# A change to a kernel

A Trainium2 kernel in raw Bass. Each change is traced through the code before it is run; then its result is given, and at the end why.

## The inputs

From the reference program:

~~~python
D_MODEL = 1024
BATCH = 1
SEQ = 256
DEPTH = 2
CHUNK = 64
D_CONV = D_MODEL // 4
CONV_WIDTH = 31
SB_HEAD_DIM = 64
D_SB = D_MODEL // 2
N_SB_HEADS = D_SB // SB_HEAD_DIM
RET_HEAD_DIM = 64
D_RET = D_MODEL // 4
N_RET_HEADS = D_RET // RET_HEAD_DIM
D_MIX = D_CONV + D_SB + D_RET
D_IN_PROJ = 2 * D_CONV + 3 * D_SB + 4 * D_RET
D_FF = ((8 * D_MODEL // 3 + 127) // 128) * 128
Q_BLOCK = 128
ROPE_BASE = 10000.0
EPS = 1e-6
GRID_W = 64
CTX_LEN = 256
N_HEADS = 8
Q_LORA = 384
KV_LORA = 256
QK_NOPE = 64
QK_ROPE = 32
V_HEAD = 64
ATTN_SCALE = (QK_NOPE + QK_ROPE) ** -0.5
HY_WIDTH = 512
HY_EMB = 17
HY_FILTER_HIDDEN = 64
HY_DECAY_MIN = -math.log(1e-2) / 1.5
HY_DECAY_MAX = -math.log(1e-2) / 0.3
D_FF_2 = 2816
N_EXPERTS = 8
TOP_K = 2
N_DENSE = (DEPTH + 1) // 2
N_MOE = DEPTH // 2
KV_START = Q_LORA
HY_START = KV_START + KV_LORA + QK_ROPE
GATE_START = HY_START + 3 * HY_WIDTH
IN_COLS = GATE_START + 2 * D_MODEL
_drawn_inputs = setup_inputs
def setup_inputs(seed=0):
    out = dict(first_inputs(seed))
    for name, value in second_inputs(seed + 1).items():
        if name != "x":
            out[name + "_2"] = value
    return out
def setup_inputs(seed=0):
    import zlib
    import numpy as np
    out = dict(_drawn_inputs(seed))
    spreads = {}
    factors = {'ffn1_norm': 2.791,
     'conv_ln_g': 4.416,
     'conv_ln_b': 5.982,
     'ret_norm_g': 5.092,
     'ffn2_norm': 4.08,
     'ctx_2': 3.856,
     'norm1_g_2': 3.638,
     'norm2_g_2': 4.852,
     'q_norm_g_2': 8.0,
     'kv_norm_g_2': 8.0,
     'w_uk_2': 2.801,
     'hy_short_b_2': 4.221,
     'hy_b1_2': 8.0,
     'hy_b2_2': 5.566,
     'hy_freq_2': 8.0,
     'hy_decay_2': 4.145,
     'final_g_2': 2.843}
    for name, (base, spread) in spreads.items():
        noise = np.random.default_rng([zlib.crc32(name.encode()), seed]).standard_normal(out[name].shape)
        drawn = base * np.exp(spread * noise) if base else spread * noise
        out[name] = __import__('jax').numpy.asarray(drawn.astype(out[name].dtype))
    for name, factor in factors.items():
        out[name] = (out[name] * factor).astype(out[name].dtype)
    return out
~~~

## The kernel

This version passes the check below. Parts that the changes do not touch are left out, as marked.

~~~python
from contextlib import ExitStack
import math
import concourse.bass as bass
from concourse import mybir
import numpy as np
F32 = mybir.dt.float32
F32R = mybir.dt.float32r
ALU = mybir.AluOpType
ACT = mybir.ActivationFunctionType
AX = mybir.AxisListType
T = 256
D = 1024
KT = D // 128
FF = 2816
# ... lines 15 to 26 left out
MODS = 13
# ... lines 28 to 32 left out
PI_BELOW = 3.1415925
# ... lines 34 to 63 left out
    def next(self, k):
        self.seen[k] += 1
        return self.base[k] + self.seen[k]
# ... lines 67 to 82 left out
def program(nc, A, out):
    with ExitStack() as ctx:
        def sb(name, shape, dt=F32):
            return ctx.enter_context(nc.sbuf_tensor(name, shape, dt))
        def sem(name):
            return ctx.enter_context(nc.semaphore(name))
# ... lines 89 to 92 left out
        S = sb("scratch", [128, 6144])
# ... lines 94 to 97 left out
        TT = sb("TT", [128, KT, T])
# ... lines 99 to 101 left out
        G = nc.alloc_sbuf_tensor_at("gscratch", [128, 2 * KT * T], F32, offset=g_at)
# ... lines 103 to 125 left out
        ones = sb("ones", [128, 128])
# ... lines 127 to 145 left out
        small = sb("small", [128, 64])
# ... lines 147 to 158 left out
        VP = M[:, 32 * 256:32 * 256 + 2 * 288].rearrange("p (i n) -> p i n", i=2)
        CY = m(36, 2)
        U = m(0, 12)
# ... lines 162 to 168 stand in the diff
                                  "dve_to_act", "act_done", "dve_done", "dve_to_pool", "act_to_pool")}
        pe_to_act, pe_to_dve, act_to_pe, act_to_dve, dve_to_pe, dve_to_act, act_done, dve_done = (
            hs[n] for n in ("pe_to_act", "pe_to_dve", "act_to_pe", "act_to_dve", "dve_to_pe", "dve_to_act",
                            "act_done", "dve_done"))
        dve_to_pool, act_to_pool = hs["dve_to_pool"], hs["act_to_pool"]
        landed = [sem(f"landed{s}") for s in range(RAW)]
        weight_high = sem("weight_high")
        weight_split = sem("weight_split")
        weight_used = sem("weight_used")
        consts_in = sem("consts_in")
        vectors_in = sem("vectors_in")
        table_in = sem("table_in")
        stored = sem("stored")
        kept_in = sem("kept_in")
        kept_out = sem("kept_out")
# ... lines 184 to 189 stand in the diff
        z_ready, z_taken, soft, cum_in, cum_ready, cum_taken, w_ready, y_ready, y_high, y_split = (
            sem(n) for n in ("z_ready", "z_taken", "soft", "cum_in", "cum_ready", "cum_taken", "w_ready", "y_ready",
                             "y_high", "y_split"))
        rot_ready, rot_done, ret_ready, ret_decayed, ret_out, ret_y, means, centered, squares, variances = (
            sem(n) for n in ("rot_ready", "rot_done", "ret_ready", "ret_decayed", "ret_out", "ret_y", "means",
                             "centered", "squares", "variances"))
        dev_ready, conv_scaled, ret_scaled, tail_high, tail_split = (
            sem(n) for n in ("dev_ready", "conv_scaled", "ret_scaled", "tail_high", "tail_split"))
# ... lines 198 to 200 left out
        def ffn_units(wg, wu, u0, wd):
            us = []
            for kind, f in FFN:
                if kind == "down":
                    us.append((wd[f * 128:(f + 1) * 128, :].rearrange("p (k n) -> p k n", k=KT), KT, 128))
                else:
                    us.append(cols(wg if kind == "gate" else wu, (u0 if kind == "up" else 0) + f * 128, 128))
            return us
# ... lines 209 to 265 left out
        for inst, l, full in MIXES:
# ... lines 267 to 277 left out
        def bank(h):
            return W[:, h, :] if h < 4 else ACC[:, 2 * (h - 4):2 * (h - 4) + 2, :].rearrange("p a t -> p (a t)")
# ... lines 280 to 292 left out
        def mod_loads(u):
            return u // 16 * (2 if u % 16 % MODS < 16 - MODS else 1) + u % 16 // MODS + 1
        fc, fsn, fs0 = (S[:, i * 512:(i + 1) * 512].rearrange("p (a f) -> p a f", a=2) for i in range(3))
        fcn = S[:, 1536:1792].rearrange("p (a f) -> p a f", a=2)
        ginv = S[:, 1792:2816].rearrange("p (f t) -> p f t", f=4)
        KF = S[:, 2816:5376].rearrange("p (f n) -> p f n", f=5)
        w1s, w2s, zs = S[0:17, 5376:5440], S[0:64, 5440:5504], S[0:17, 5504:5760]
# ... lines 300 to 306 stand in the diff
        ENV = TT[:, :, :].rearrange("p (a s x) t -> p a s (x t)", a=2, s=2)
        ZT = G[:, 0:1024].rearrange("p (a n) -> p a n", a=2)
        TMP = G[:, 1024:2048].rearrange("p (a n) -> p a n", a=2)
        YF = G[:, 2048:4096].rearrange("p (f n) -> p f n", f=4)
        P2 = S[:, 2816:3840].rearrange("p (a n) -> p a n", a=2)
        PT2 = S[:, 3840:4864].rearrange("p (a n) -> p a n", a=2)
        ROT = S[:, 4864:5376].rearrange("p (a t) -> p a t", a=2)
        QROT = S[:, 2816:4864].rearrange("p (a b t) -> p a b t", a=4, b=2)
        Y = TT[:, 0:4, :].rearrange("p k t -> p (k t)")
# ... lines 316 to 322 stand in the diff
        LONG = [1024] * start["c0in"]
        for inst, l, full in MIXES:
            if inst == "c1":
# ... lines 326 to 332 left out
        TOKENS = 1024
# ... lines 334 to 364 left out
        def _(sp):
            def load(g, unit, i=None):
                src, kt, nn = unit
                item = 0 if i is None else i * FFU
                if g >= RAW:
                    sp.wait_ge(weight_used, g - RAW + 1 + item)
                s = g % RAW
                sp.dma_start(raw[:, s, 0:kt * nn].rearrange("p (k n) -> p k n", k=kt), src).then_inc(landed[s], 16)
            def stream(name, units, then={}):
                assert sizes[name] == len(units), name
                for n, unit in enumerate(units):
                    load(start[name] + n, unit)
                    if n in then:
                        mods(*then[n])
# ... lines 379 to 384 stand in the diff
                        sp.wait_ge(mod_used, 16 * group)
                    at = g * 2048 + c * 1024
                    sp.dma_start(mod_slot(u), A["w_mod_2"][l][k * 128:(k + 1) * 128, at:at + 1024]
                                 ).then_inc(mod_landed[u % 16 % MODS], 16)
            sp.dma_start(ident[:, :], A["k_ident"]).then_inc(vectors_in, 16)
            for i, name in enumerate(("x", "ctx_2")):
                sp.dma_start(S[:, TOKENS + i * 2048:TOKENS + (i + 1) * 2048].rearrange("p (a d) -> p a d", a=2),
                             A[name][0].rearrange("(a p) d -> p a d", p=128)).then_inc(vectors_in, 16)
            for dst, src in vectors[:HALF_V]:
                sp.dma_start(dst, src).then_inc(vectors_in, 16)
            for l in range(2):
                w1, w2 = A["ffn1_w_in"][l], A["ffn1_w_out"][l]
                stream(("ffn1", l), ffn_units(w1, w1, FF, w2),
                       {RAW - 1: (1, MODS, 16), 24: (2, 0, MODS)} if l else {24: (0, 0, MODS)})
# ... lines 399 to 405 stand in the diff
                    stream("ffx", units, {4: (4, 6, MODS), RAW - 1: (4, MODS, 16), 24: (5, 0, MODS)})
                    stream("ffc", units, {RAW - 1: (5, MODS, 16)})
                stream(inst + "in", in2_units(l, full), {RAW - 1: (3, MODS, 16)} if inst == "c0" else {})
                stream(inst + "qkv", qkv_units(l, full))
                if full:
                    stream(inst + "merge", merge_units(l), {12: (4, 0, 6)} if inst == "x0" else {})
                    stream(inst + "out", [cols(A["w_out_2"][l], n * 128, 128) for n in range(KT)])
            sp.wait_ge(plan_ready, 1)
# ... lines 414 to 420 left out
            n_items = sp.value_load(plan[0:1, 40:41], min_val=1, max_val=ITEMS)
            with sp.Fori(0, n_items) as i:
                units = expert(i)
                for n in range(RAW, FFU):
                    load(MOE + n, units[n], i)
# ... lines 426 to 432 stand in the diff
            def const(dst, src):
                pool.dma_start(dst, src).then_inc(consts_in, 16)
# ... lines 435 to 459 stand in the diff
            pool.wait_ge(stored, 32)
        @block.tensor
        def _(pe):
            heard = Heard("pe", hs)
            mm = nc.tensor.matmul
            def f32(o, a, b, start=True, stop=True):
                return mm(o, a, b, start=start, stop=stop, skip_group_check=True)
# ... lines 467 to 472 left out
            def linear(p, units, x, to, token_major=(), by_tile=False, group=None):
                N = len(units)
                for n, (kt, nn) in enumerate(units):
# ... lines 476 to 490 left out
                    last.then_inc(weight_used, 1)
                for n in range(max(N - 4, 0), N):
                    pe.wait_ge(hs[to(n) + "_to_pe"], heard.next(to(n) + "_to_pe"))
            def norm(kt=KT, squared=False, o=W[:, 0, 0:T]):
                for k in range(kt):
                    if not squared:
                        pe.wait_ge(act_to_pe, heard.next("act_to_pe"))
                    last = f32(o, ones[:, :], TT[:, k, :], k == 0, k == kt - 1)
                last.then_inc(pe_to_act, 1)
            def modulate(group, k0, k1, o):
                for k in range(k0, k1):
                    for c in range(2):
                        u = 16 * group + 2 * k + c
                        pe.wait_ge(mod_landed[u % 16 % MODS], 16 * mod_loads(u))
# ... lines 505 to 514 left out
            def ffn(name, group=None):
                p = start[name]
                for n, (kind, f) in enumerate(FFN):
# ... lines 518 to 529 left out
                    else:
# ... lines 531 to 534 left out
                        for k in range(KT):
                            if n == 0:
                                pe.wait_ge(dve_to_pe, heard.next("dve_to_pe"))
                            w = slice(k * 128, (k + 1) * 128)
                            mm(o, wh[:, w], HB[:, k, :], start=k == 0, stop=False, skip_group_check=True)
# ... lines 540 to 545 stand in the diff
                    pe.wait_ge(weight_split, p + n + 1)
                    return whi[:, (p + n) % SPLIT, :], wlo[:, (p + n) % RAW, :]
                def column(n):
# ... lines 549 to 556 left out
                    last.then_inc(weight_used, 1)
                def rows(n, kt, nn, k0):
# ... lines 559 to 565 left out
                    last.then_inc(weight_used, 1)
# ... lines 567 to 660 left out
                for n, k in enumerate(OUT_ORDER):
# ... lines 662 to 670 left out
                    last.then_inc(weight_used, 1)
            def attention(KN):
                nk = KN // 128
                for i in range(16 + 2):
                    if i < 16:
                        h, j = i // 2, i % 2
                        f32(W[:, i % 2, 0:KN], TT[0:96, h, j * 128:(j + 1) * 128], KTt[:, h, 0:KN]
                            ).then_inc(pe_to_dve, 1)
# ... lines 679 to 684 left out
                    if i >= 2:
                        pe.wait_ge(act_to_pe, heard.next("act_to_pe"))
                        h = (i - 2) // 2
                        for a in range(nk):
                            last = f32(ACC[0:64, 2 * (i % 2), 0:128], V2[:, a, h * 64:(h + 1) * 64],
# ... lines 690 to 725 stand in the diff
                                                   ident[:, :])
                last.then_inc(pe_to_act, 1)
                pe.wait_ge(act_to_pe, heard.next("act_to_pe"))
                for f in range(4):
                    for a in range(2):
                        last = f32(bank(4 + f), (fc, fsn)[f // 2][:, a, f % 2 * 128:f % 2 * 128 + 128], ZT[:, a, :],
                                   a == 0, a == 1)
                last.then_inc(pe_to_dve, 1)
                pe.wait_ge(dve_to_pe, heard.next("dve_to_pe"))
                for c in range(4):
                    for f in range(4):
                        last = f32(W[:, c, 0:T], YF[:, f, c * 128:(c + 1) * 128], ginv[:, f, :], f == 0, f == 3)
                last.then_inc(pe_to_dve, 1)
            def mix2(inst, full):
# ... lines 740 to 745 left out
                last.then_inc(pe_to_dve, 1)
# ... lines 747 to 755 left out
                if x:
                    for h in range(8):
                        last = f32(W[0:96, h // 2, h % 2 * T:h % 2 * T + T], perm96[:, :], TT[0:96, h, :])
# ... lines 759 to 765 stand in the diff
                pe.wait_ge(dve_to_pe, heard.next("dve_to_pe"))
                linear(start[inst + "out"], [(KT, 128)] * KT, lambda n: (Hhi, Hlo), lambda n: "act")
            def gather(tok):
# ... lines 769 to 773 left out
            def scatter(r):
# ... lines 775 to 779 left out
                last.then_inc(pe_to_dve, 1)
# ... lines 781 to 786 left out
            def item(i):
                pe.wait_ge(act_to_pe, heard.next("act_to_pe"))
                for n, (kind, g, j) in enumerate(ITEM):
                    parts = GROUPS[g] // 128
                    if kind == "down" and j == 0:
                        if g == NG - 1:
                            pe.wait_ge(act_to_pe, heard.next("act_to_pe"))
# ... lines 794 to 838 left out
            for k in range(KT):
                for a in range(2):
                    src = TOKENS + a * D + k * 128
# ... lines 842 to 847 left out
            for k in range(KT):
                for a in range(2):
                    src = TOKENS + 2048 + a * D + k * 128
# ... lines 851 to 888 left out
            for i, h in enumerate((Hhi, Hlo)):
                for a in range(2):
                    for k in range(KT):
                        at = a * D + k * 128
                        dst = W[:, at // 512, at % 512:at % 512 + 128] if i == 0 else ACC[:, at // T, at % T:at % T + 128]
# ... lines 894 to 929 left out
        def _(act):
            heard = Heard("act", hs)
            A_ = nc.scalar.activation
            def link(ins):
                ins.then_inc(act_done, 1)
                act.wait_ge(act_done, heard.next("act_done"))
            def tell(name):
                A_(small[0:1, 50:51], small[0:1, 51:52], ACT.Copy)
                act.drain().then_inc(hs[name], 1)
            done = [0]
            def upto(n, end=MOE):
                while done[0] < min(n, end):
                    g = done[0]
                    act.wait_ge(landed[g % RAW], 16 * (g // RAW + 1))
                    if g >= SPLIT:
                        act.wait_ge(weight_used, g - SPLIT + 1)
                    A_(whi[:, g % SPLIT, 0:LONG[g]], raw[:, g % RAW, 0:LONG[g]], ACT.Copy).then_inc(weight_high, 1)
                    done[0] += 1
            def linear(p, units, to, evac):
                for n in range(len(units)):
                    upto(p + n + 1 + LEAD)
                    if to(n) == "act":
                        act.wait_ge(weight_used, p + n + 1)
                        evac(n, W[:, n % 4, :]).then_inc(act_to_pe, 1)
            def norm(src, kt=KT, shift=None, dst=None, at=0, after="one", ahead=None, o=W[:, 0, 0:T]):
                if after == "one":
                    act.wait_ge(dve_to_act, heard.next("dve_to_act"))
                for k in range(kt if after != "squared" else 0):
                    if after == "tiles":
                        act.wait_ge(dve_to_act, heard.next("dve_to_act"))
                    A_(TT[:, k, :], src[:, k, :], ACT.Square).then_inc(act_to_pe, 1)
# ... lines 961 to 963 left out
                A_(R[:, :], o, ACT.Sqrt, bias=epsc, scale=1.0 / (kt * 128)).then_inc(act_to_dve, 1)
                if dst is not None:
                    for k in range(kt):
                        act.wait_ge(dve_to_act, heard.next("dve_to_act"))
                        A_(dst[:, at + k, :], TT[:, k, :], ACT.Identity,
                           bias=zeroc if shift is None else shift(k)).then_inc(act_to_dve, 1)
            def rows_out(group, o):
                act.wait_ge(mod_used, 16 * group + 16)
                A_(MR[:, :], o, ACT.Copy).then_inc(rows_ready, 1)
            def ffn(name):
                p, base, N, at = start[name], HALVES[name], FFU, AT
                def high(f):
                    act.wait_ge(dve_to_act, heard.next("dve_to_act"))
                    if f >= 2:
                        act.wait_ge(weight_used, p + at[("down", f - 2)] + 1)
                    A_(hhi[:, f % 2, 0:T], hd[:, f % 3, 0:T], ACT.Copy).then_inc(act_to_dve, 1)
                upto(p + SPLIT)
                for f in range(NF):
# ... lines 982 to 987 stand in the diff
                    upto(p + n + SPLIT + 1)
                high(NF - 1)
                upto(p + N + AHEAD - 1)
            def mix1(l):
                p = start["in", l]
                def evac(n):
                    b = W[:, n % 4, 0:T]
                    if n < 2:
                        return A_(CA[:, n, :], b, ACT.Copy)
# ... lines 997 to 1003 left out
                def take(i):
# ... lines 1005 to 1007 left out
                    A_(SE[:, four, :], ACC4[:, :, 0:384], ACT.Abs, scale=0.125).then_inc(z_taken, 1)
# ... lines 1009 to 1013 left out
                def weigh(i):
                    four = slice(4 * i, 4 * i + 4)
                    act.wait_ge(cum_taken, 2 * l + i + 1)
                    A_(SZ[:, four, :], SZ[:, four, :], ACT.Exp).then_inc(w_ready, 1)
                for n in range(IN1):
                    upto(p + n + 1 + LEAD)
                    if n == 22:
                        act.wait_ge(ret_out, l + 1)
                        A_(TT[:, 6:8, :], W[:, 2, :].rearrange("p (a t) -> p a t", a=2), ACT.Copy).then_inc(ret_y, 1)
# ... lines 1023 to 1026 left out
                    if n not in (16, 20, 21, 22):
# ... lines 1028 to 1030 left out
                        elif n == 23:
                            A_(V1[:, :, :], W[:, 0:2, :], ACT.Copy).then_inc(proj_out, 2)
# ... lines 1033 to 1042 left out
                A_(R[:, :], W[:, 3, 0:T], ACT.Sqrt, bias=epsc, scale=1.0 / 256).then_inc(dev_ready, 1)
                for i in range(2):
                    act.wait_ge(y_ready, 2 * l + i + 1)
                    A_(Ghi[:, 2 + 2 * i:4 + 2 * i, :], ACC[:, 4 * i:4 * i + 4:2, :], ACT.Copy).then_inc(y_high, 1)
# ... lines 1047 to 1050 left out
                A_(Ghi[:, 0:2, :], TT[:, 0:2, :], ACT.Copy).then_inc(tail_high, 1)
                act.wait_ge(ret_scaled, l + 1)
                A_(Ghi[:, 6:8, :], TT[:, 6:8, :], ACT.Copy).then_inc(tail_high, 1)
                upto(start["out", l] + KT + AHEAD - 1)
            def out_and_square(p, res):
                def evac(n, b):
                    act.wait_ge(dve_to_act, heard.next("dve_to_act"))
                    return A_(TT[:, n, :], res[:, n, :], ACT.Square)
                linear(p, [(KT, 128)] * KT, lambda n: "act", evac)
            def split_x(src, a, dst, b, n):
                A_(dst[:, b:b + n, :], src[:, a:a + n, :], ACT.Copy).then_inc(act_to_dve, 1)
            def attention(KN):
                for i in range(17):
                    if i < 16:
                        act.wait_ge(dve_to_act, heard.next("dve_to_act"))
                        c = i % 2 * 4
                        A_(P2[:, i % 2, 0:KN], W[:, i % 2, 0:KN], ACT.Exp, bias=small[:, c:c + 1], scale=SCALE,
                           accum_out=small[:, c + 1:c + 2]).then_inc(act_to_dve, 1)
# ... lines 1069 to 1097 stand in the diff
                t0 = T if x else 0
                norm(X if x else C, shift=lambda k: MOD[:, l, k, st:st + 1], dst=Hhi)
                if inst == "c0":
                    rows_out(3, W[:, 3, :])
                def evac_in(n, b):
                    return A_(PQ[:, n if full else n + 3, :], b[:, 0:T], ACT.Copy)
# ... lines 1104 to 1124 left out
                act.wait_ge(dve_to_act, heard.next("dve_to_act"))
# ... lines 1126 to 1246 left out
        def _(dve):
            heard = Heard("dve", hs)
            V = nc.vector
            def link(ins):
                ins.then_inc(dve_done, 1)
                dve.wait_ge(dve_done, heard.next("dve_done"))
            def tell(name):
                V.memset(small[0:1, 48:49], 0.0)
                dve.drain().then_inc(hs[name], 1)
            def settle():
                tell("dve_done")
                dve.wait_ge(dve_done, heard.next("dve_done"))
# ... lines 1259 to 1274 left out
            def norm(src, gain, kt=KT, shift=None, hi=None, lo=None, at=0, to=None, told=False, ahead=None):
# ... lines 1276 to 1281 left out
                def low(k):
                    dve.wait_ge(act_to_dve, heard.next("act_to_dve"))
                    V.scalar_tensor_tensor(lo[:, at + k, :], TT[:, k, :], 0.0 if shift is None else shift(k),
                                           hi[:, at + k, :].bitcast(F32), ALU.add, ALU.subtract).then_inc(dve_to_pe, 1)
                for k in range(kt):
                    ins = V.scalar_tensor_tensor((TT if to is None else to)[:, k, :], src[:, k, :], gain(k), R[:, :],
                                                 ALU.mult, ALU.mult)
                    if hi is not None:
                        ins.then_inc(dve_to_act, 1)
# ... lines 1291 to 1303 left out
            def hidden(name, group):
# ... lines 1305 to 1307 left out
                def low(f):
                    dve.wait_ge(act_to_dve, heard.next("act_to_dve"))
                    V.tensor_tensor(hlo[:, f % 2, 0:T], hd[:, f % 3, 0:T], hhi[:, f % 2, 0:T].bitcast(F32),
                                    ALU.subtract).then_inc(dve_to_pe, 1)
                upto(p + SPLIT)
                for f in range(NF):
                    n = at[("up", f)]
                    if group is not None and f == 1:
                        take_rows(group, W[:, 3, :])
                    dve.wait_ge(weight_used, p + n)
                    sum_halves(gs[:, f % 2, 0:T], 2 * f % 3).then_inc(halves_taken, 1)
# ... lines 1319 to 1324 stand in the diff
                    dve.wait_ge(gated, HALVES[name] // 2 + f + 1)
                    V.tensor_tensor(hd[:, f % 3, 0:T], sg[:, f % 2, 0:T], us[:, f % 2, 0:T], ALU.mult).then_inc(dve_to_act, 1)
                    upto(p + n + SPLIT + 1)
                low(NF - 1)
                upto(p + N + AHEAD - 1)
            def summed(name, n):
                if n < KT - 2:
                    dve.wait_ge(sum_ready, SUMS[name] + n // 2 + 1)
                else:
                    dve.wait_ge(weight_used, start[name] + sizes[name])
            def ffn(name, gate, res, group=None, tiles=True):
                hidden(name, group)
                for n in range(KT):
                    summed(name, n)
                    ins = V.scalar_tensor_tensor(res[:, n, :], ACC[:, n, :], gate(n), res[:, n, :], ALU.mult, ALU.add)
                    if tiles:
                        ins.then_inc(dve_to_act, 1)
            def split_lo(src, a, hi, lo, b, n):
                dve.wait_ge(act_to_dve, heard.next("act_to_dve"))
# ... lines 1344 to 1348 left out
            def mix1(l):
# ... lines 1350 to 1423 left out
                for n in range(KT):
                    summed(("out", l), n)
                    V.tensor_tensor(X[:, n, :], X[:, n, :], YT[:, n, :], ALU.add).then_inc(dve_to_act, 1)
            def attention(KN, OA):
                for i in range(18):
                    c = i % 2 * 4
                    if i < 16:
                        dve.wait_ge(pe_to_dve, heard.next("pe_to_dve"))
                        link(V.tensor_reduce(small[:, c + 2:c + 3], W[:, i % 2, 0:KN], AX.X, ALU.max))
                        V.tensor_scalar(small[:, c:c + 1], small[:, c + 2:c + 3], -SCALE, None, ALU.mult
                                        ).then_inc(dve_to_act, 1)
                    if i >= 2:
                        dve.wait_ge(pe_to_dve, heard.next("pe_to_dve"))
# ... lines 1437 to 1439 left out
                    if i < 16:
                        dve.wait_ge(act_to_dve, heard.next("act_to_dve"))
                        link(V.reciprocal(small[:, c + 3:c + 4], small[:, c + 1:c + 2]))
                        V.tensor_scalar(P2[:, i % 2, 0:KN], P2[:, i % 2, 0:KN], small[:, c + 3:c + 4], None, ALU.mult
                                        ).then_inc(dve_to_pe, 1)
            tables = 0
            def sine_argument(b, o):
                link(V.tensor_scalar(u_s, o, b, fq, ALU.add, ALU.mult))
                link(V.tensor_scalar(k_s, u_s, 1.0 / (2 * math.pi), ROUND, ALU.mult, ALU.add))
# ... lines 1449 to 1486 stand in the diff
                    kr, ki, ka = KF[:, f, :], KF[:, 2 + f, :], KF[:, 4 if f == 0 else 1, :]
                    V.tensor_tensor(YF[:, f, :], zr, kr, ALU.mult)
                    V.tensor_tensor(TMP[:, 0, :], zi, ki, ALU.mult)
                    V.tensor_tensor(YF[:, 2 + f, :], zr, ki, ALU.mult)
                    V.tensor_tensor(TMP[:, 1, :], zi, ka, ALU.mult)
                    settle()
                    V.tensor_tensor(YF[:, f, :], YF[:, f, :], TMP[:, 0, :], ALU.subtract)
                    V.tensor_tensor(YF[:, 2 + f, :], YF[:, 2 + f, :], TMP[:, 1, :], ALU.add)
                    settle()
                tell("dve_to_pe")
                for c in range(4):
                    bias = PV[:, 3, 66 + 4 * l + c:67 + 4 * l + c]
                    V.tensor_scalar(U[:, c, :], U[:, c, :], bias, None, ALU.mult)
# ... lines 1500 to 1506 stand in the diff
            def mix2(inst, full, l):
                x = inst[0] == "x"
                st = 0 if x else 1
# ... lines 1510 to 1523 left out
                linear(start[inst + "in"], IN2(full), to_in2(full), evac_in, extra if inst == "c0" else None)
                settle()
                if full:
                    V.tensor_tensor(U[:, 0:4, :], U[:, 0:4, :], U[:, 4:8, :], ALU.mult)
                dve.wait_ge(pe_to_dve, heard.next("pe_to_dve"))
                if x:
                    link(V.tensor_tensor(ROT[64:96, 0, :], W[64:96, 1, 0:T], mcos[64:96, :], ALU.mult))
                    link(V.tensor_tensor(ROT[64:96, 1, :], W[64:96, 2, 0:T], msin[64:96, :], ALU.mult))
                    link(V.tensor_tensor(ROT[64:96, 0, :], ROT[64:96, 0, :], ROT[64:96, 1, :], ALU.add))
                else:
                    link(V.tensor_copy(ROT[64:96, 0, :], W[64:96, 1, 0:T]))
# ... lines 1535 to 1541 left out
                dve.wait_ge(weight_used, start[inst + "qkv"] + sizes[inst + "qkv"])
                tell("dve_to_pool")
                if x:
                    dve.wait_ge(pe_to_dve, heard.next("pe_to_dve"))
                    for h in range(8):
                        rotate(TT[0:96, h, :], TT[0:96, h, :], W[0:96, h // 2, h % 2 * T:h % 2 * T + T], mcos[:, :],
# ... lines 1548 to 1554 stand in the diff
                def evac_merge(n, b):
                    j = n // 4
                    if n % 4 == 2:
                        dve.wait_ge(act_to_dve, heard.next("act_to_dve"))
# ... lines 1559 to 1568 left out
                def evac_out(n, b):
                    V.scalar_tensor_tensor(res[:, n, :], b[:, 0:T], MOD[:, l, 16 + n, st:st + 1], res[:, n, :],
                                           ALU.mult, ALU.add).then_inc(dve_to_act, 1)
# ... lines 1572 to 1580 left out
            def split_rows():
                dve.wait_ge(act_to_dve, heard.next("act_to_dve"))
                V.tensor_tensor(Ylo[:, :], Y, Yhi[:, :].bitcast(F32), ALU.subtract).then_inc(dve_to_pe, 1)
            def add_tiles(r):
                dve.wait_ge(pe_to_dve, heard.next("pe_to_dve"))
# ... lines 1586 to 1743 left out
def tables():
# ... lines 1745 to 1792 left out
    got = dict(k_plan=plan, k_ident=ident, k_tri=tri, k_blk=blk, k_perm64=perm64, k_perm96=perm96, k_selk=selk, k_mask=diag,
               k_mcos=mcos, k_msin=msin, k_ret=ret, k_decay=decay.reshape(128, -1), k_dft=dft, k_hyz=hyz,
               k_negt=-tl.reshape(2, 128).T, k_earlier=earlier)
    return {k: np.ascontiguousarray(v, dtype=f) for k, v in got.items()}
def kernel(**inputs):
# ... lines 1798 to 1800 left out
    arrays, A = {}, {}
    for name, a in [*inputs.items(), *tables().items()]:
        a = np.ascontiguousarray(a)
        arrays[f"in_{name}"] = a
        A[name] = nc.dram_tensor(f"in_{name}", a.shape, mybir.dt.from_np(a.dtype), kind="ExternalInput").ap()
# ... lines 1806 to 1810 left out
~~~

## The check

Each version is built for the chip and then run in the instruction-level simulator with its race detector on. The run must end, and the outputs must be finite and agree with the reference within bounds. A version can fail by a data race, a semaphore race, a deadlock, NaN or inf, wrong values, a read of memory that it has not written, or a refusal by the build. The simulator fills memory that was never written with NaN and refuses most reads of bytes that still belong to an earlier tile.

## Change 1, to the kernel above

~~~diff
--- before.py
+++ after.py
@@ -162,7 +162,7 @@
         PQ = m(12, 6)
         KTt = M[0:96, 18 * 256:34 * 256].rearrange("p (h n) -> p h n", h=8)
         V2 = M[:, 34 * 256:42 * 256].rearrange("p (a n) -> p a n", a=4)
-        kept = nc.dram_tensor("kept", (128, 5 * 512), F32).ap()
+        kept = [nc.dram_tensor(f"kept{l}", (128, 5 * 512), F32).ap() for l in range(2)]
         ACC = ctx.enter_context(nc.psum_tensor("ACC", [128, KT, T], F32))
         W = ctx.enter_context(nc.psum_tensor("W", [128, 4, 512], F32))
         hs = {n: sem(n) for n in ("pe_to_act", "pe_to_dve", "act_to_pe", "act_to_dve", "dve_to_pe",
@@ -184,6 +184,10 @@
         plan_ready = sem("plan_ready")
         sum_ready = sem("sum_ready")
         halves_taken, gated = sem("halves_taken"), sem("gated")
+        filter_in, sine_in, sine_arg, sine_out, envelope, raw_taps, damped, magnitude = (
+            sem(n) for n in ("filter_in", "sine_in", "sine_arg", "sine_out", "envelope", "raw_taps", "damped", "magnitude"))
+        tap_sums, parts_ready, freq_ready, freq_taken = (
+            sem(n) for n in ("tap_sums", "parts_ready", "freq_ready", "freq_taken"))
         mod_landed = [sem(f"mod_landed{s}") for s in range(MODS)]
         mod_used, rows_ready, rows_turned = (sem(n) for n in ("mod_used", "rows_ready", "rows_turned"))
         proj_out, conv_step = sem("proj_out"), sem("conv_step")
@@ -300,7 +304,7 @@
         fq, b1c, b2c = (S[0:64, c:c + 1] for c in (5760, 5761, 5762))
         negt = S[:, 5763:5765]
         HH = G[:, 0:2048].rearrange("p (a s n) -> p a s n", a=2, s=2)
-        u_s, k_s, s_s = (G[0:64, c:c + 256] for c in (0, 256, 512))
+        u_s, k_s, s_s = G[0:64, 0:256], G[0:64, 256:512], S[0:64, 5768:6024]
         DECAY = G[:, 2048:3072]
         HSUM = G[:, 2048:3072].rearrange("p (a n) -> p a n", a=2)
         w3 = G[0:64, 3072:4096]
@@ -316,7 +320,9 @@
         YP = ACC[:, 0:4, :].rearrange("p k t -> p (k t)")
         TOKhi, TOKlo = (g[:, :, :].rearrange("p (a x) t -> p a (x t)", a=2) for g in (Ghi, Glo))
         GP = ACC[:, 4:8, :].rearrange("p k (x t) -> p (k x) t", x=2)
-        rn = small[:, 32:36]
+        rn = [small[:, 32 + 4 * l:36 + 4 * l] for l in range(2)]
+        FILTERS = {("ffn2", 0): 0, "ffc": 1}
+        NT = 10
         QKV = lambda full: ([(3, 96)] * 8 if full else []) + [(2, 128)] * 8
         IN2 = lambda full: [(KT, 128)] * (18 if full else 3)
         MERGE = [(KT, 128), (KT, 128), (4, 128), (4, 128)] * KT
@@ -379,6 +385,8 @@
             def mods(group, first, last):
                 for u in range(16 * group + first, 16 * group + last):
                     l, g, k, c = group // 3, group % 3, u % 16 // 2, u % 2
+                    if u == 16:
+                        sp.wait_ge(kept_out, 16)
                     if u % 16 >= MODS:
                         sp.wait_ge(mod_used, 16 * group + (u % 16 - MODS) // 2 * 2 + 2)
                     elif group:
@@ -399,7 +407,7 @@
                 stream(("in", l), in1_units(l), {RAW - 1: (2 * l, MODS, 16)})
                 stream(("out", l), out1_units(l))
                 w1, w2 = A["ffn2_w_in"][l], A["ffn2_w_out"][l]
-                stream(("ffn2", l), ffn_units(w1, w1, FF, w2), {24: (2 * l + 1, 0, MODS)})
+                stream(("ffn2", l), ffn_units(w1, w1, FF, w2), {24 if l else 53: (2 * l + 1, 0, MODS)})
             for inst, l, full in MIXES:
                 if inst == "c1":
                     units = ffn_units(A["ffn_w_gate_2"][0], A["ffn_w_up_2"][0], 0, A["ffn_w_down_2"][0])
@@ -426,7 +434,6 @@
                 units = expert(i + 1)
                 for n in range(RAW):
                     load(MOE + FFU + n, units[n], i)
-        NT = 10
         @block.gpsimd
         def _(pool):
             heard = Heard("pool", hs)
@@ -435,25 +442,27 @@
             for dst, name in CONSTS:
                 const(dst, A[name])
             const(rt[:, :, :], A["moe_router_2"][0].rearrange("(k p) e -> p k e", p=128))
+            def filter_tables(name, l):
+                pool.wait_ge(weight_used, start[name] + 1)
+                for dst, src in ((S[:, 0:2816], A["k_dft"]), (w3, A["hy_w3_2"][l]),
+                                 (DECAY, A["hy_decay_2"][l].rearrange("a b -> (a b)").partition_broadcast(128)),
+                                 (w1s, A["hy_w1_2"][l]), (w2s, A["hy_w2_2"][l]), (zs, A["k_hyz"]), (negt, A["k_negt"]),
+                                 (fq, A["hy_freq_2"][l].rearrange("(a b) -> a b", b=1)),
+                                 (b1c, A["hy_b1_2"][l].rearrange("(a b) -> a b", b=1)),
+                                 (b2c, A["hy_b2_2"][l].rearrange("(a b) -> a b", b=1))):
+                    pool.dma_start(dst, src).then_inc(filter_in, 16)
+                pool.wait_ge(freq_taken, 5 * l + 5)
+                pool.dma_start(kept[l], S[:, 2816:5376]).then_inc(kept_out, 16)
+            filter_tables(("ffn2", 0), 0)
             for inst, l, full in MIXES:
+                if inst == "c1":
+                    filter_tables("ffc", 1)
                 if full:
                     pool.wait_ge(dve_to_pool, heard.next("dve_to_pool"))
-                    if inst == "x0":
-                        pool.dma_start(S[:, 0:2816], A["k_dft"]).then_inc(table_in, 16)
-                        pool.wait_ge(dve_to_pool, heard.next("dve_to_pool"))
-                        pool.wait_ge(kept_out, 16)
-                        pool.dma_start(S[:, 2816:5376], kept).then_inc(kept_in, 16)
-                        continue
-                    for dst, src in ((S[:, 0:2816], A["k_dft"]), (w3, A["hy_w3_2"][l]),
-                                     (DECAY, A["hy_decay_2"][l].rearrange("a b -> (a b)").partition_broadcast(128)),
-                                     (w1s, A["hy_w1_2"][l]), (w2s, A["hy_w2_2"][l]), (zs, A["k_hyz"]), (negt, A["k_negt"]),
-                                     (fq, A["hy_freq_2"][l].rearrange("(a b) -> a b", b=1)),
-                                     (b1c, A["hy_b1_2"][l].rearrange("(a b) -> a b", b=1)),
-                                     (b2c, A["hy_b2_2"][l].rearrange("(a b) -> a b", b=1))):
-                        pool.dma_start(dst, src).then_inc(table_in, 16)
-                    if inst == "c0":
-                        pool.wait_ge(act_to_pool, heard.next("act_to_pool"))
-                        pool.dma_start(kept, S[:, 2816:5376]).then_inc(kept_out, 16)
+                    pool.dma_start(S[:, 0:2816], A["k_dft"]).then_inc(table_in, 16)
+                    pool.wait_ge(dve_to_pool, heard.next("dve_to_pool"))
+                    pool.wait_ge(kept_out, 16 * l + 16)
+                    pool.dma_start(S[:, 2816:5376], kept[l]).then_inc(kept_in, 16)
             for a in range(2):
                 pool.wait_ge(act_to_pool, heard.next("act_to_pool"))
                 pool.dma_start(out[0, a * 128:(a + 1) * 128, :], S[:, a * 1024:(a + 1) * 1024]).then_inc(stored, 16)
@@ -540,6 +549,8 @@
                             last = mm(o[:, 0:T], wl[:, w], Hhi[:, k, :], start=False, stop=k == KT - 1,
                                       skip_group_check=True)
                     last.then_inc(weight_used, 1)
+                    if name in FILTERS and kind == "up" and f >= 2:
+                        filter_step(FILTERS[name], f - 2)
             def mix1(l):
                 p, outs = start["in", l], OUTS * l
                 def split(n):
@@ -690,36 +701,39 @@
                                        PT2[:, i % 2, a * 128:(a + 1) * 128], a == 0, a == nk - 1)
                         last.then_inc(pe_to_dve, 1)
             tables = 0
-            def hyena_filter():
-                f32(W[0:64, 0, 0:T], w1s, zs).then_inc(pe_to_dve, 1)
-                pe.wait_ge(act_to_pe, heard.next("act_to_pe"))
-                f32(W[0:64, 1, 0:T], w2s, s_s).then_inc(pe_to_dve, 1)
-                pe.wait_ge(act_to_pe, heard.next("act_to_pe"))
-                for a in range(2):
-                    for c in range(2):
-                        last = f32(W[:, 2 * a + c, :], s_s[:, a * 128:(a + 1) * 128], w3[:, c * 512:(c + 1) * 512])
-                last.then_inc(pe_to_dve, 1)
-                pe.wait_ge(act_to_pe, heard.next("act_to_pe"))
-                for c in range(4):
-                    for n in range(4):
-                        last = f32(W[:, 0, c:c + 1], ENV[:, n // 2, n % 2, c * 128:(c + 1) * 128], ones[:, 0:1],
-                                   n == 0, n == 3)
-                last.then_inc(pe_to_dve, 1)
-                pe.wait_ge(dve_to_pe, heard.next("dve_to_pe"))
-                for f in range(5):
+            def filter_step(l, step):
+                o = W[:, 3, :]
+                if step == 0:
+                    pe.wait_ge(filter_in, 16 * NT * (l + 1))
+                    f32(o[0:64, 0:T], w1s, zs).then_inc(sine_in, 1)
+                elif step == 2:
+                    pe.wait_ge(sine_out, 2 * l + 1)
+                    f32(o[0:64, 0:T], w2s, s_s).then_inc(sine_in, 1)
+                elif 4 <= step < 8:
+                    a, c = (step - 4) // 2, step % 2
+                    pe.wait_ge(sine_out, 2 * l + 2)
+                    pe.wait_ge(damped, 4 * l + step - 4)
+                    f32(o, s_s[:, a * 128:(a + 1) * 128], w3[:, c * 512:(c + 1) * 512]).then_inc(raw_taps, 1)
+                elif step == 9:
+                    pe.wait_ge(magnitude, l + 1)
+                    for c in range(4):
+                        for n in range(4):
+                            last = f32(o[:, c:c + 1], ENV[:, n // 2, n % 2, c * 128:(c + 1) * 128], ones[:, 0:1], n == 0, n == 3)
+                    last.then_inc(tap_sums, 1)
+                elif 11 <= step < 16:
+                    f = step - 11
                     table = (fc, fc, fs0, fs0, fcn)[f]
-                    o = W[:, 1, :] if f == 4 else bank(4 + f)
+                    pe.wait_ge(parts_ready, l + 1)
+                    pe.wait_ge(freq_taken, 5 * l + f)
                     for a in range(2):
                         last = f32(o, table[:, a, f % 2 * 128:f % 2 * 128 + 128],
                                    HSUM[:, a, :] if f in (0, 1, 4) else HH[:, a, 0, :], a == 0, a == 1)
-            def hyena(again):
+                    last.then_inc(freq_ready, 1)
+            def hyena():
                 nonlocal tables
-                tables += 1 if again else NT
+                tables += 1
                 pe.wait_ge(table_in, 16 * tables)
-                if again:
-                    pe.wait_ge(dve_to_pe, heard.next("dve_to_pe"))
-                else:
-                    hyena_filter()
+                pe.wait_ge(dve_to_pe, heard.next("dve_to_pe"))
                 for i in range(4):
                     for a in range(2):
                         last = nc.tensor.transpose(W[:, 2 + a, i * 128:(i + 1) * 128], U[:, i, a * 128:(a + 1) * 128],
@@ -759,7 +773,7 @@
                     last.then_inc(pe_to_dve, 1)
                     pe.wait_ge(dve_to_pe, heard.next("dve_to_pe"))
                 attention(512 if x else 256)
-                hyena(inst == "x0")
+                hyena()
                 pe.wait_ge(dve_to_pe, heard.next("dve_to_pe"))
                 linear(start[inst + "merge"], MERGE,
                        lambda n: ((Hhi, Hlo), (Hhi, Hlo), (Ghi, Glo), (Ghi[:, 4:8, :], Glo[:, 4:8, :]))[n % 4], to_merge)
@@ -982,6 +996,8 @@
                     n = at[("up", f)]
                     act.wait_ge(halves_taken, base + 2 * f + 1)
                     A_(sg[:, f % 2, 0:T], gs[:, f % 2, 0:T], ACT.Silu).then_inc(gated, 1)
+                    if name in FILTERS and f >= 2:
+                        filter_step(FILTERS[name], f - 2)
                     upto(p + n + SPLIT - 1)
                     if f >= 1:
                         high(f - 1)
@@ -1069,29 +1085,27 @@
                     if i >= 1:
                         act.wait_ge(pe_to_act, heard.next("pe_to_act"))
                         A_(PT2[:, (i - 1) % 2, 0:KN], W[:, 2 + (i - 1) % 2, 0:KN], ACT.Copy).then_inc(act_to_pe, 1)
-            def hyena_filter():
-                for _ in range(2):
-                    act.wait_ge(dve_to_act, heard.next("dve_to_act"))
-                    A_(s_s, u_s, ACT.Sin).then_inc(act_to_pe, 1)
-                act.wait_ge(dve_to_act, heard.next("dve_to_act"))
-                link(A_(DECAY, DECAY, ACT.Abs))
-                for a in range(2):
-                    A_(ENV[:, a, :, :].rearrange("p s n -> p (s n)"), DECAY, ACT.Exp, scale=negt[:, a:a + 1])
-                tell("act_to_dve")
-                act.wait_ge(dve_to_act, heard.next("dve_to_act"))
-                A_(ENV[:, :, :, :], HH[:, :, :, :], ACT.Abs).then_inc(act_to_pe, 1)
+            def filter_step(l, step):
+                if step in (1, 3):
+                    act.wait_ge(sine_arg, 2 * l + step // 2 + 1)
+                    A_(s_s, u_s, ACT.Sin).then_inc(sine_out, 1)
+                if step == 2:
+                    act.wait_ge(filter_in, 16 * NT * (l + 1))
+                    link(A_(DECAY, DECAY, ACT.Abs))
+                    for a in range(2):
+                        last = A_(ENV[:, a, :, :].rearrange("p s n -> p (s n)"), DECAY, ACT.Exp, scale=negt[:, a:a + 1])
+                    last.then_inc(envelope, 1)
+                if step == 8:
+                    act.wait_ge(damped, 4 * l + 4)
+                    A_(ENV[:, :, :, :], HH[:, :, :, :], ACT.Abs).then_inc(magnitude, 1)
+                if 12 <= step < 17:
+                    f = step - 12
+                    act.wait_ge(freq_ready, 5 * l + f + 1)
+                    A_(KF[:, f, :], W[:, 3, :], ACT.Copy).then_inc(freq_taken, 1)
             def hyena(inst):
-                if inst != "x0":
-                    hyena_filter()
                 act.wait_ge(pe_to_act, heard.next("pe_to_act"))
-                if inst != "x0":
-                    for f in range(5):
-                        A_(KF[:, f, :], W[:, 1, :] if f == 4 else bank(4 + f), ACT.Copy)
                 A_(ZT[:, :, :], W[:, 2:4, :], ACT.Copy)
                 tell("act_to_pe")
-                if inst == "c0":
-                    tell("act_to_pool")
-                    act.wait_ge(kept_out, 16)
             def mix2(inst, full, l):
                 x = inst[0] == "x"
                 st = 0 if x else 1
@@ -1319,6 +1333,8 @@
                     upto(p + n + SPLIT - 1)
                     if f >= 1:
                         low(f - 1)
+                    if name in FILTERS and f >= 2:
+                        filter_step(FILTERS[name], f - 2)
                     dve.wait_ge(weight_used, p + n + 1)
                     sum_halves(us[:, f % 2, 0:T], (2 * f + 1) % 3).then_inc(halves_taken, 1)
                     dve.wait_ge(halves_taken, HALVES[name] + 2 * f + 2)
@@ -1449,38 +1465,37 @@
                 link(V.tensor_scalar(k_s, k_s, ROUND, None, ALU.subtract))
                 link(V.scalar_tensor_tensor(u_s, k_s, -TWO_PI_HI, u_s, ALU.mult, ALU.add))
                 link(V.scalar_tensor_tensor(u_s, k_s, -TWO_PI_LO, u_s, ALU.mult, ALU.add))
-                V.tensor_scalar(u_s, u_s, PI_BELOW, -PI_BELOW, ALU.min, ALU.max).then_inc(dve_to_act, 1)
-            def hyena_filter():
-                dve.wait_ge(pe_to_dve, heard.next("pe_to_dve"))
-                sine_argument(b1c, W[0:64, 0, 0:T])
-                dve.wait_ge(pe_to_dve, heard.next("pe_to_dve"))
-                sine_argument(b2c, W[0:64, 1, 0:T])
-                dve.wait_ge(pe_to_dve, heard.next("pe_to_dve"))
-                tell("dve_to_act")
-                dve.wait_ge(act_to_dve, heard.next("act_to_dve"))
-                for a in range(2):
-                    for s in range(2):
-                        V.tensor_tensor(HH[:, a, s, :], W[:, 2 * a + s, :], ENV[:, a, s, :], ALU.mult)
+                V.tensor_scalar(u_s, u_s, PI_BELOW, -PI_BELOW, ALU.min, ALU.max).then_inc(sine_arg, 1)
+            def filter_step(l, step):
+                o = W[:, 3, :]
+                if step in (1, 3):
+                    dve.wait_ge(sine_in, 2 * l + step // 2 + 1)
+                    sine_argument((b1c, b2c)[step // 2], o[0:64, 0:T])
+                if 5 <= step < 9:
+                    a, c = (step - 5) // 2, (step - 5) % 2
+                    dve.wait_ge(envelope, l + 1)
+                    dve.wait_ge(raw_taps, 4 * l + step - 4)
+                    if step < 8:
+                        V.tensor_tensor(HH[:, a, c, :], o, ENV[:, a, c, :], ALU.mult).then_inc(damped, 1)
+                        if step == 6:
+                            dve.wait_ge(damped, 4 * l + 2)
+                            link(V.memset(HH[0:1, 0, 1, :], 0.0))
+                    else:
+                        V.tensor_tensor(HH[:, a, c, :], o, ENV[:, a, c, :], ALU.mult).then_inc(damped, 1)
+                if step == 10:
+                    dve.wait_ge(tap_sums, l + 1)
+                    dve.wait_ge(damped, 4 * l + 4)
+                    V.reciprocal(rn[l], o[:, 0:4])
+                    link(V.tensor_tensor(HSUM[:, :, :], HH[:, :, 0, :], HH[:, :, 1, :], ALU.add))
+                    V.tensor_tensor(HH[:, :, 0, :], HH[:, :, 0, :], HH[:, :, 1, :], ALU.subtract).then_inc(parts_ready, 1)
+            hyenas = 0
+            def hyena(l):
+                nonlocal hyenas
                 settle()
-                link(V.memset(HH[0:1, 0, 1, :], 0.0))
-                tell("dve_to_act")
-                dve.wait_ge(pe_to_dve, heard.next("pe_to_dve"))
-                V.reciprocal(rn, W[:, 0, 0:4])
-                V.tensor_tensor(HSUM[:, :, :], HH[:, :, 0, :], HH[:, :, 1, :], ALU.add)
-                settle()
-                V.tensor_tensor(HH[:, :, 0, :], HH[:, :, 0, :], HH[:, :, 1, :], ALU.subtract).then_inc(dve_to_pe, 1)
-            def hyena(l, again):
-                nonlocal tables
-                settle()
-                if again:
-                    tell("dve_to_pool")
-                    tell("dve_to_pe")
-                tables += 1 if again else NT
-                if again:
-                    dve.wait_ge(kept_in, 16)
-                else:
-                    dve.wait_ge(table_in, 16 * tables)
-                    hyena_filter()
+                tell("dve_to_pool")
+                tell("dve_to_pe")
+                hyenas += 1
+                dve.wait_ge(kept_in, 16 * hyenas)
                 dve.wait_ge(pe_to_dve, heard.next("pe_to_dve"))
                 for f in range(2):
                     zr, zi = bank(4 + f), bank(6 + f)
@@ -1500,7 +1515,7 @@
                 settle()
                 dve.wait_ge(pe_to_dve, heard.next("pe_to_dve"))
                 for c in range(4):
-                    V.scalar_tensor_tensor(U[:, 4 + c, :], W[:, c, 0:T], rn[:, c:c + 1], U[:, c, :], ALU.mult, ALU.add)
+                    V.scalar_tensor_tensor(U[:, 4 + c, :], W[:, c, 0:T], rn[l][:, c:c + 1], U[:, c, :], ALU.mult, ALU.add)
                 settle()
                 V.tensor_tensor(U[:, 4:8, :], U[:, 4:8, :], U[:, 8:12, :], ALU.mult)
                 settle()
@@ -1548,7 +1563,7 @@
                                msin[:, :], (QROT[0:96, h % 4, 0, :], QROT[0:96, h % 4, 1, :]))
                     tell("dve_to_pe")
                 attention(512 if x else 256, PQ)
-                hyena(l, inst == "x0")
+                hyena(l)
                 tell("dve_to_act")
                 split_lo(PQ, 0, Ghi, Glo, 0, 4)
                 split_lo(U, 4, Ghi, Glo, 4, 4).then_inc(dve_to_pe, 1)
~~~

### Trace

1. Hunks, in order.
 - `kept` becomes two DRAM tensors, `kept0` and `kept1`.
 - Twelve new semaphores appear, `filter_in` to `freq_taken`.
 - `s_s` moves from G[512:768] to S[5768:6024].
 - `rn` becomes two slices, small[32:36] and small[36:40]. `FILTERS` maps `("ffn2", 0)` to 0 and `"ffc"` to 1.
 - SP: at `u == 16` it waits `kept_out` 16, and the group 1 loads move from unit 24 to unit 53 of `("ffn2", 0)`.
 - Pool: `filter_tables` runs for both filters and writes `kept[l]`. Every full mix then loads `k_dft` and `kept[l]`.
 - PE, ACT and DVE: `filter_step` is interleaved in the ffn loops at f >= 2, using W bank 3, TT (ENV), G and S.
 - `hyena` loses its filter part on the three engines. ACT loses `act.wait_ge(kept_out, 16)`.

2. Is W bank 3 free inside the ffn loops? The halves go through `sum_halves(gs[:, f % 2, 0:T], 2 * f % 3)`, so through indices 0 to 2. `take_rows(group, W[:, 3, :])` runs on DVE at f = 1, before that iteration's `sum_halves`. Filter step 0 comes after the up unit of f = 2. That is half 5, reusing the index of half 2, whose `halves_taken` follows `take_rows` in DVE order. The PE wait itself is in lines left out, but the three-index rotation needs it.

3. Steps by hand, l = 0.
 - Step 0 (f=2): PE waits `filter_in` 160. NT = 10 DMAs of 16 give 160.
 - Step 1: DVE waits `sine_in` 1, and its last operation gives `sine_arg` 1. ACT then gives `sine_out` 1.
 - Step 2: PE waits `sine_out` 1 before overwriting bank 3. Step 3 repeats this with count 2.
 - Steps 4 to 7: PE waits `damped` 0, 1, 2, 3 and gives `raw_taps` 1 to 4.
 - Steps 5 to 8: DVE waits `raw_taps` 1 to 4 and gives `damped` 1 to 4.
 - Step 8, ACT: `damped` 4, then `magnitude` 1. Step 9, PE: `tap_sums` 1. Step 10, DVE: `parts_ready` 1.
 - Steps 11 to 15: PE waits `freq_taken` 0 to 4. Steps 12 to 16: ACT gives 1 to 5.
 For l = 1 the bases are 160, 2, 4 and 5, and the counts agree. Each bank 3 overwrite waits for its previous reader.

4. Does the new `s_s` survive? HH[0,0] is G[0:512], over u_s and k_s. It is first written at step 5, after `raw_taps` 1, which PE issues only after `sine_out` 2, so ACT has read u_s. The old `s_s` range would be hit by HH[0,1] at step 6 while PE still reads `s_s` for step 7. The new range 5768:6024 lies past `negt` (5765) and below 6144. HSUM over DECAY is written after `envelope`. The memset at step 6 waits `damped` 2 and is linked before step 8 gives `damped` 4.

5. Could SP's new wait deadlock? SP loads unit 53 of `("ffn2", 0)`, then waits `kept_out` 16. That needs ACT step 16 at f = 18, which follows `upto(p + n + SPLIT + 1)` for f = 17. So unit at(up, 17) + SPLIT must have landed. With a gate, up, down order that starts its downs two groups late, up 17 is unit 50; one group late, it is 51. The bound holds for SPLIT <= 3 or SPLIT <= 2 respectively. FFN and SPLIT are in lines left out. The number 53 looks chosen to sit at this edge, but the printed lines do not settle it.

6. Pool and semaphore counts in the mixes. Each full mix gives `dve_to_pool` twice, once after qkv and once in `hyena`, and Pool waits twice. `table_in` rises by 16 per full mix, matching PE's `tables += 1`. `kept_in` waits are 16, 32, 48 for c0, x0, x1. The `kept_out` waits are 16, 16 and 32. `act_to_pool` lost one tell and one wait together.

7. Who orders the reuse of S after the `kept` store? `pool.dma_start(kept[l], S[:, 2816:5376]).then_inc(kept_out, 16)` reads KF. The Trainium skill's DMA page says that only the full completion semaphore shows that a transfer is done; issue and later work on the queue do not.
 For l = 0, SP waits `kept_out` 16 before the mods of group 1. PE waits `mod_landed` for those, and later DVE and ACT work hangs on PE. This closes for uses of S after that modulation.

8. For l = 1 the store is issued when `freq_taken` is 10, at f = 18 of ffc. The guard `if u == 16` is met once, in group 1, and asks for 16, a value already reached. The only wait for 32 is Pool's own: `pool.wait_ge(kept_out, 16 * l + 16)` with l = 1. Pool reaches it in x1, after both `dve_to_pool` waits, just before the `kept_in` load.

9. Which writes to S[2816:5376] come before that? `ROT` is S[4864:5376]. In c1, DVE takes the else branch: `link(V.tensor_copy(ROT[64:96, 0, :], W[64:96, 1, 0:T]))`. Before it stands `dve.wait_ge(pe_to_dve, ...)`, and PE's work there depends on weights from SP and on ACT. None of those descends from `kept_out` 32. In x1, `QROT` (2816:4864) and ACT's `P2` (2816:3840) are also written before `hyena`, thus before any `kept_in`.

10. Could some other chain carry it? In the earlier version `kept_out` reached only 16, so unchanged lines left out can hold no useful wait for 32. Pool's table load in x1 increments `table_in`, but it comes after c1's ROT write. The finding: the DMA read of S[64:96, 4864:5376] for `kept[1]` and DVE's ROT write in c1 have no ordering between them. The store may finish long before in practice, yet no semaphore says so, and the removed `act.wait_ge(kept_out, 16)` used to hold that role for c0.

11. Remaining places. `ENV` in TT is first written at f = 4, after the ffn norm's readers have fed PE. Operands are legal: PSUM is read by DVE and ACT only, and the Pool DMAs touch SBUF and DRAM. small[36:40] may have other users, in lines left out.

12. Weighing: the counts inside the filter agree and bank 3 is handed over properly. The SP wait at unit 53 is tight, but rests on unseen constants. The unguarded reuse of KF after the second store is present on every schedule as a missing order, so a race report on scratch S around c1 is the forecast. A deadlock at unit 53 is the lesser possibility.

Verdict before the run: it fails with a data race (chance of passing: 14 in 100).

### Result

The version deadlocked.

~~~text
DeadlockException: Deadlock detected!
simulate(): machine quiescent with 19 timeline(s) still parked — deadlock:
  core 0 I-20460: parked on SemWait { wait: SyncWait { sync_type: semaphore, id: 136, ant_name: Some("sine_arg"), wait_mode: sem_ge_imm, wait_value: Some(1), wait_reg: None }, receive_overhead_ns: 8 }
  core 0 I-25539: parked on SemWait { wait: SyncWait { sync_type: semaphore, id: 121, ant_name: Some("weight_high"), wait_mode: sem_ge_imm, wait_value: Some(111), wait_reg: None }, receive_overhead_ns: 7 }
  core 0 I-2602: parked on SemWait { wait: SyncWait { sync_type: semaphore, id: 145, ant_name: Some("freq_taken"), wait_mode: sem_ge_imm, wait_value: Some(5), wait_reg: None }, receive_overhead_ns: 8 }
[cut]
~~~

## Trying a fix

The message, cut after three waits, holds ACT at sine_arg 1, Pool at freq_taken 5 and another engine, likely DVE, at weight_high 111. At f = 3 ACT runs filter step 1 before upto(p + n + SPLIT - 1) and high(2). DVE runs its upto and low(2), which need those, before the step that gives sine_arg. The added ACT call sets this cycle off; moving it behind high follows DVE's order. Trace step 5's bound also matters: if p is 98 (66 + 24 + 8, likely), count 111 puts ACT's needed unit before step 16 at 57, beyond SP's 53. Moving the mods to 60 clears it. Trace steps 7 to 10 also leave the second store unordered against ROT, so DVE gets a kept_out wait.

~~~diff
--- before.py
+++ after.py
@@ -408,5 +408,5 @@
                 stream(("out", l), out1_units(l))
                 w1, w2 = A["ffn2_w_in"][l], A["ffn2_w_out"][l]
-                stream(("ffn2", l), ffn_units(w1, w1, FF, w2), {24 if l else 53: (2 * l + 1, 0, MODS)})
+                stream(("ffn2", l), ffn_units(w1, w1, FF, w2), {24 if l else 60: (2 * l + 1, 0, MODS)})
             for inst, l, full in MIXES:
                 if inst == "c1":
@@ -997,9 +997,9 @@
                     act.wait_ge(halves_taken, base + 2 * f + 1)
                     A_(sg[:, f % 2, 0:T], gs[:, f % 2, 0:T], ACT.Silu).then_inc(gated, 1)
-                    if name in FILTERS and f >= 2:
-                        filter_step(FILTERS[name], f - 2)
                     upto(p + n + SPLIT - 1)
                     if f >= 1:
                         high(f - 1)
+                    if name in FILTERS and f >= 2:
+                        filter_step(FILTERS[name], f - 2)
                     upto(p + n + SPLIT + 1)
                 high(NF - 1)
@@ -1538,4 +1538,5 @@
                         take_rows(3, ACC4[:, 0, :])
                 linear(start[inst + "in"], IN2(full), to_in2(full), evac_in, extra if inst == "c0" else None)
+                dve.wait_ge(kept_out, 16 * l + 16)
                 settle()
                 if full:
~~~

ACT now gives the high weights and high(f - 1) before it waits for a filter result, so DVE can reach the matching step. Unit 60 leaves three units beyond the likely 57. The kept_out waits ask for 16 and 32, and both stores are issued from the ffn loops before the mixes, so they should end. The main risks are a left-out use of S or G that overlaps the filter, or group 1 rows needed earlier than unit 60. Chance of passing: 62 in 100.

The patched version passed the check.

The run confirms that the three edits together pass; the patched version was not run on a chip. Moving the ACT call cures the cycle and keeps the interleaved filter. Unit 57, and so the need to go past 53, rests on left-out lines; 60 gives up seven units of lead for group 1. No run tested it or the DVE wait alone; that wait could stand before the ROT copy. "both stores are issued from the ffn loops before the mixes" is false: Pool issues them, the second after x0.

## Why change 1 failed

The deciding rule comes from the code: each engine runs its stream in order, so a wait can never end when its producer lies behind another wait that only the first engine's later lines satisfy. Before the change, the ffn loops had no ACT wait on later DVE work ahead of `upto` and `high`. A chip would hang as well: the Trainium skill's page on debugging hangs lists unsatisfiable semaphore waits as a cause.

The trace in hindsight. Step 3 failed. It matched increments with waits ("DVE waits `sine_in` 1, and its last operation gives `sine_arg` 1. ACT then gives `sine_out` 1") and assumed that each engine reaches its filter step freely. It never set the position of `filter_step` in the ACT loop beside that in the DVE loop, though both hunks print it. Step 12 leaned on "the counts inside the filter agree", which is true but says nothing of the order in each stream, and so it forecast a race report where the run deadlocked.

Step 5 looked for a deadlock only at SP's unit 53. The run of the change stopped long before f = 18, so that edge was not reached, and the patched version moved it to 60. Whether 53 would have deadlocked is not shown.

The race of steps 8 to 10 was not reached either, as the deadlock came first. In the patched version `dve.wait_ge(kept_out, 16 * l + 16)` asks for 32 in c1 before the ROT write, which is the order that those steps found missing.

To carry over. When steps joined by semaphores are interleaved into existing loops on several engines, write one trip of each engine's loop side by side and check that no new wait stands ahead of increments its producer needs first. Matching counts alone do not show this.
